# A change to a kernel

A Trainium2 kernel in raw Bass. Each change is traced through the code before it is run; then its result is given, and at the end why.

## The inputs

From the reference program:

~~~python
D_MODEL = 1024
BATCH = 1
SEQ = 512
DEPTH = 2
N_MIXERS = 2
POOL_WINDOWS = (2, 4, 8, 16)
N_POOL_GROUPS = len(POOL_WINDOWS)
POOL_GROUP_DIM = D_MODEL // N_POOL_GROUPS
HEAD_DIM = 64
N_HEADS = D_MODEL // HEAD_DIM
DIL_CONFIGS = ((128, 1), (512, 4), (2048, 16))
N_DIL_GROUPS = len(DIL_CONFIGS)
ATTN_WIDTH = N_HEADS * HEAD_DIM
QKV_WIDTH = N_DIL_GROUPS * 3 * ATTN_WIDTH
D_FF = 2816
MACARON_WEIGHT = 0.5
ALPHA = (2.0 * DEPTH) ** 0.25
BETA = (8.0 * DEPTH) ** -0.25
LN_EPS = 1e-5
MASK_VALUE = -1e30
N_A = DEPTH // 2
N_B = DEPTH - N_A
N_META = 16
A_EXPAND = 128
A_HEADS = D_MODEL // A_EXPAND
A_DV = D_MODEL // A_HEADS
A_CHUNK = 64
B_HEADS = 16
B_HDIM = D_MODEL // B_HEADS
Q_BLOCK = 128
FG_BIAS_INIT = 2.0
D_FF_2 = ((8 * D_MODEL // 3 + 63) // 64) * 64
CONV_W = 3
EPS = 1e-6
_drawn_inputs = setup_inputs
def setup_inputs(seed=0):
    out = dict(first_inputs(seed))
    for name, value in second_inputs(seed + 1).items():
        if name != "x":
            out[name + "_2"] = value
    return out
def setup_inputs(seed=0):
    import zlib
    import numpy as np
    out = dict(_drawn_inputs(seed))
    spreads = {}
    factors = {}
    for name, (base, spread) in spreads.items():
        noise = np.random.default_rng([zlib.crc32(name.encode()), seed]).standard_normal(out[name].shape)
        drawn = base * np.exp(spread * noise) if base else spread * noise
        out[name] = jnp.asarray(drawn.astype(out[name].dtype))
    for name, factor in factors.items():
        out[name] = (out[name] * factor).astype(out[name].dtype)
    return out
~~~

## The kernel

This version passes the check below. Parts that the changes do not touch are left out, as marked.

~~~python
from contextlib import ExitStack
import numpy as np
import concourse.bass as bass
from concourse import mybir
F32 = mybir.dt.float32
F32R = mybir.dt.float32r
ACT = mybir.ActivationFunctionType
ALU = mybir.AluOpType
AX_X = mybir.AxisListType.X
P = 128
D = 1024
KD = D // P
S = 512
META = 16
T = S + META
TAIL = S + 4
FF = 2816
KF = FF // P
FF2 = 2752
assert FF2 == FF - P // 2
RING = 4
AHEAD = 2
# ... lines 23 to 32 left out
HD = 64
# ... lines 34 to 37 left out
CH = 64
FG = 32
FB = 5
FOX_PIECES = (((0, 0, S),), ((1, P, T - P), (0, S, META), (4, S, META)), ((2, 2 * P, T - 2 * P), (3, 3 * P, T - 3 * P)))
FOX_SPLIT = 2 * P
# ... lines 43 to 48 stand in the diff
    sizes = [(f"ln_{what}{l}{j}", KD) for l in range(2) for j in range(3) for what in ("gain", "bias")]
    sizes += [("pool_scale", KD)]
    sizes += [(f"norm{l}{j}", KD) for l in range(2) for j in range(4)]
    sizes += [(f"conv{l}{part}{tap}", KF) for l in range(2) for part in "gv" for tap in range(3)]
# ... lines 53 to 57 left out
PARAM, N_PARAM = param_columns()
# ... lines 59 to 68 left out
def constants():
# ... lines 70 to 86 left out
    for odd in range(2):
        first = query // R4 < (80 if odd else 48)
# ... lines 89 to 99 left out
def plan():
    stages = []
    at = dict(
        u0=0,
        t0=0,
        z0=0,
        e0=0,
        h0=0,
        x0=0,
        n0=0,
        g0=0,
# ... lines 111 to 115 left out
        v0=0,
        a0=0,
# ... lines 118 to 123 stand in the diff
        held = [st["halved"] for st in stages if "halved" in st][-1:] or [0]
        stages.append(dict(kind=kind, led=max(0, lead - AHEAD), held=held[0], **at, **more))
        for key, n in counts.items():
            at[key + "0"] += n
# ... lines 128 to 131 left out
        add(kind, dict(u=units, t=KD, z=halved, e=halved * len(chunks), **sums, **more.pop("counts")),
            chunks=chunks, halved=halved, lead=lead, **more)
    def project(source, src0, chunks, coef, l, j, lead, early=0):
# ... lines 135 to 138 left out
        return dict(i=1, s=2 * KD, y=2 * KD, x=2 * KD) if outs else {}
    def project2(units, chunks, lead, tok, after, *outs, early=0):
        down("project2", units, chunks, lead, counts=dict(v=1, a=2 * KD, **inputs(*outs)), after=after, outs=outs,
             tok=tok, early=early)
    def ffn2(l, lead, tok_in, tok_out, after, *outs):
# ... lines 144 to 150 stand in the diff
    add("pool_in", dict(u=KD, t=KD, h=KD))
    add("pool_group", dict(u=2, t=KD, h=KD))
    project("h", KD, (KD,), 1.0, 0, 1, lead=4)
# ... lines 154 to 169 left out
STAGES, UNITS = plan()
def weight_stream(w):
# ... lines 172 to 175 left out
    at = 0
    def put(u):
        nonlocal at
        units[at, :, :u.shape[1]] = u
# ... lines 180 to 188 stand in the diff
            k = 0
            for kn in K_CHUNKS:
                put(d[n][:, k:k + kn])
                k += kn
    def every(m):
# ... lines 194 to 201 left out
        put(np.concatenate([two[g][e] for g in range(2) for e in range(2)], axis=1))
# ... lines 203 to 216 left out
        for part in range(4):
# ... lines 218 to 239 left out
def build(nc, wstream, xT, metaT, params, consts, out):
    with ExitStack() as ctx:
        top = [0]
        def at(name, shape, dt=F32, offset=None):
            size = -(-int(np.prod(shape[1:])) * 4 // 64) * 64
            if offset is None:
                offset = top[0]
                top[0] += size
            assert base + offset + size <= nc.sbuf_usable_end, (name, offset, size)
            return nc.alloc_sbuf_tensor_at(name, shape, dt, offset=base + offset)
        def sem(name):
            return ctx.enter_context(nc.semaphore(name))
        base = -(-nc.sbuf_base // 64) * 64
        raw = at("raw", [P, RING, KD, P])
        w_hi = at("w_hi", [P, RING, KD, P], F32R)
        w_lo = at("w_lo", [P, RING, KD, P], F32R)
        res = at("res", [P, KD, T])
# ... lines 257 to 270 left out
        pair = at("pair", [P, 2, T])
        upad2_at = top[0]
# ... lines 273 to 279 stand in the diff
        assert top[0] <= hidden0 + KF * T * 4
        top[0] = hidden0 + (KF + 2 * KD) * T * 4
        win = at("win", [P, 2, RIGHT + S])
        top[0] = mixer0
# ... lines 284 to 290 left out
        bias = at("bias", [P, 4, S])
# ... lines 292 to 298 left out
        top[0] = hidden0 + KD * T * 4
# ... lines 300 to 312 left out
        top[0] = hidden0 + (KF + KD) * T * 4
# ... lines 314 to 322 left out
        top[0] = hidden0 + KD * T * 4
# ... lines 324 to 328 left out
        top[0] = hidden0 + (KF + KD) * T * 4
# ... lines 330 to 344 left out
        ps = ctx.enter_context(nc.psum_tensor("ps", [P, 8, 512], F32))
        s_load = [sem(f"s_load{i}") for i in range(RING)]
# ... lines 347 to 349 left out
        s_hi = sem("s_hi")
        s_lo = sem("s_lo")
        s_unit = sem("s_unit")
        s_evac = sem("s_evac")
        s_silu = sem("s_silu")
        s_hhi = sem("s_hhi")
        s_hlo = sem("s_hlo")
# ... lines 357 to 363 left out
        s_nrm = sem("s_nrm")
        s_aff = sem("s_aff")
        s_scale = sem("s_scale")
        s_xhi = sem("s_xhi")
# ... lines 368 to 370 left out
        s_pad = sem("s_pad")
        s_win = sem("s_win")
# ... lines 373 to 378 stand in the diff
        s_root1 = sem("s_root1")
        s_root2 = sem("s_root2")
# ... lines 381 to 399 left out
        def psv(slot, tok=S):
            if two_banks(tok):
                return ps[:, 2 * slot:2 * slot + 2, 0:tok // 2]
            return ps[:, 2 * slot, 0:S]
        def sbv(ap, tok=S):
# ... lines 405 to 416 left out
        def beside(st, k, tile=None, split=None):
# ... lines 418 to 443 left out
        def at_start(i):
            return isinstance(i, int) and i == 0
        def follower(st):
            return STAGES[STAGES.index(st) + 1]
        def mean_bank(h):
            return 1 if h else 6
        def par_of(name, k):
            return par[:, PARAM[name] + k:PARAM[name] + k + 1]
# ... lines 452 to 457 left out
        def past(eng, s, n):
            if not (isinstance(n, int) and n < 1):
                eng.wait_ge(s, n)
# ... lines 461 to 484 left out
        def fox_maxima(p, half):
            bank = 4 if half else 6
            return ps[:, bank:bank + 2, :].rearrange("p a n -> p (a n)")
        def fox_sum(p, part, ones):
# ... lines 489 to 494 stand in the diff
            x_in = xT.rearrange("(k p) t -> p k t", p=P)
            sp.dma_start(raw[:, 0], wstream[0]).then_inc(s_load[0], 16)
            for h in range(2):
                for k in range(0, KD, 2):
                    sp.dma_start(res[:, k:k + 2, half_cols(S, h)], x_in[:, k:k + 2, h * (S // 2):(h + 1) * (S // 2)])\
                        .then_inc(s_x[h][k // 2], 16)
                    if h == 0 and k == 0:
                        sp.dma_start(raw[:, 1], wstream[1]).then_inc(s_load[1], 16)
                for u in (2, 3) if h == 0 else ():
                    sp.dma_start(raw[:, u], wstream[u]).then_inc(s_load[u], 16)
            for dst, src in ((par[:, :], params), (ident[:, :], consts[:, C_ID:C_ID + P]),
# ... lines 506 to 508 left out
                sp.dma_start(dst, src).then_inc(s_init, 16)
            whole = UNITS // RING
# ... lines 511 to 526 left out
        def _(pe):
            x_src = (x_hi, x_lo)
            h_src = (h_hi, h_lo)
            def products(bank, slot, wt, src, k, c0, n, first, last):
                hi, lo = src
# ... lines 532 to 548 left out
            def first_units(st, count, tok):
# ... lines 550 to 556 left out
                if st["kind"] == "hgrn":
                    first = groups
                ahead = (KD // 2 if st["kind"] == "glu2" else 0) if between else KD
                hi, lo = x_src
                x0 = st["x0"] - 2 * KD
                def product(h, j, k, w, x, start, stop):
                    c0, n = half_of(tok, h)
                    bank, at0 = (2 * j + h, 0) if two_banks(tok) else (2 * j, h * n)
                    return pe.matmul(ps[:, bank, at0:at0 + n], w[:, (st["u0"] + j) % RING, k, :],
                                     x[:, k, c0:c0 + n], start=start, stop=stop)
# ... lines 567 to 583 left out
                if st["t0"]:
                    pe.wait_ge(s_evac, st["t0"])
                second = [(k, j) for k in range(both) for j in range(count)] + \
                    [(k, j) for g in groups for k in range(both, KD) for j in g]
                for k, j in second:
                    if j == 0:
                        pe.wait_ge(s_xlo, x0 + KD + k + 1)
                    product(1, j, k, w_hi, hi, k == 0, False)
                    product(1, j, k, w_lo, hi, False, False)
                    m = product(1, j, k, w_hi, lo, False, k == KD - 1)
# ... lines 594 to 612 stand in the diff
                return h_src, s_hlo, st["h0"] - sum(st["chunks"])
            def begin(st, n, ks):
                src, s_in, in0 = out_source(st)
                if ks[0] == 0:
                    pe.wait_ge(s_lo, st["u0"] + n + 1)
# ... lines 618 to 622 left out
                if ks[-1] == KD - 1:
                    m.then_inc(s_unit, 1)
            def begin_high(st, n, ks):
                (hi, _), _, in0 = out_source(st)
                if ks[0] == 0:
                    pe.wait_ge(s_lo, st["u0"] + n + 1)
# ... lines 629 to 641 left out
            def project(st):
                chunks, tok, halved = st["chunks"], st["tok"], st["halved"]
                src, s_in, in0 = out_source(st)
# ... lines 645 to 979 left out
            def fox(st):
# ... lines 981 to 1060 left out
                pe.wait_ge(s_hlo, st["h0"])
# ... lines 1062 to 1069 left out
                pe.wait_ge(s_evac, nxt["t0"])
# ... lines 1071 to 1074 left out
                begin_high(nxt, 0, range(4, KD - 1))
                weigh(KD - 1, 0, (0, 1))
# ... lines 1077 to 1083 stand in the diff
                    run[st["kind"]](st)
        @block.scalar
        def _(act):
            def split(u, slot):
                if isinstance(u, int) and u >= UNITS:
                    return
                act.wait_ge(s_load[slot], (u // RING + 1) * 16 if isinstance(u, int) else (u - slot) * 4 + 16)
                if not (isinstance(u, int) and u < RING):
                    act.wait_ge(s_unit, u - RING + 1)
                act.activation(w_hi[:, slot], raw[:, slot], ACT.Copy).then_inc(s_hi, 1)
            def split_ahead(st, i, per, j, ahead=AHEAD):
                if isinstance(i, int) and i == 0 and j < st.get("led", 0):
                    return
                u = st["u0"] + per * i + j + ahead
                split(u, u % RING if isinstance(u, int) else (st["u0"] + j + ahead) % RING)
            def load_log_exp():
                act.preload_act_table_set("natural_log_exp_and_others")
            def load(st):
                split(0, 0)
                for h in range(2):
                    for k in range(KD):
                        if k % 2 == 0:
                            act.wait_ge(s_x[h][k // 2], 16)
                        act.activation(x_hi[:, k, half_cols(S, h)], res[:, k, half_cols(S, h)], ACT.Copy)\
                            .then_inc(s_xhi, 1)
                        if h == 0 and k == 1:
                            split(1, 1)
# ... lines 1111 to 1137 stand in the diff
                def square(k, h, before):
                    act.wait_ge(s_sum, st["q0"] + 1 + 2 * before)
                    c = slice(META, T) if h is None else half_cols(S, h)
                    act.activation(pair[:, 0, c], res[:, k, c], ACT.Square).then_inc(s_sq, 1)
                def mean_square(h):
                    act.wait_ge(s_stat, 4 * st["n0"] + 2 * h + 1)
                    act.activation(pair[:, 1, half_cols(S, h)], ps[:, mean_bank(h), 0:S // 2], ACT.Square)\
                        .then_inc(s_var, 1)
                def root(h):
# ... lines 1147 to 1150 left out
                    act.activation(r, r, ACT.Exp, scale=-0.5).then_inc(s_var, 1)
                def affine(h, k):
                    n = 2 * KD * st["n0"] + KD * h + k + 1
                    r = res[:, k, half_cols(S, h)]
                    bias = par_of(f"ln_bias{st['l']}{st['j']}", k)
# ... lines 1156 to 1270 left out
                def high(p):
                    act.wait_ge(A["att"], p + 1)
                    act.activation(att_hi[:, p, META:T], att[:, p, META:T], ACT.Copy).then_inc(A["hi"], 1)
# ... lines 1274 to 1308 left out
                def high(k, h):
                    act.wait_ge(s_h, h + 1)
                    act.activation(h_hi[:, bass.ds(k, 1), out].rearrange("p a t -> p (a t)"), pair[:, 1, out],
                                   ACT.Copy).then_inc(s_hhi, 1)
# ... lines 1313 to 1442 left out
            def high(st, h, k):
                act.wait_ge(s_y, st["y0"] + KD * h + k + 1)
                c = half_cols(st["tok"], h)
                act.activation(x_hi[:, k, c], mix[:, k, c], ACT.Copy).then_inc(s_xhi, 1)
# ... lines 1447 to 1508 left out
                def high(n):
                    act.wait_ge(G["og"], 2 * n + 2)
                    act.activation(h_hi[:, bass.ds(n, 1), :].rearrange("p a t -> p (a t)"), g_o[:, :], ACT.Copy)\
                        .then_inc(s_hhi, 1)
# ... lines 1513 to 1619 left out
                def high(k):
                    act.wait_ge(FX["o"], 2 * (k + 1))
                    act.activation(h_hi[:, k, :], f_o[:, k, :], ACT.Copy).then_inc(s_hhi, 1)
# ... lines 1623 to 1640 left out
            run = dict(load=load, glu=glu, project=project, pool_in=pool_in,
                       pool_group=pool_group, attend1=attend1, glu2=glu2, project2=project2,
                       renorm=renorm, hgrn=hgrn, fox_values=fox_values, fox=fox)
# ... lines 1644 to 1647 left out
        def _(dve):
            def split(u, slot):
# ... lines 1650 to 1654 left out
                dve.tensor_tensor(w_lo[:, slot], raw[:, slot], w_hi[:, slot].bitcast(F32), ALU.subtract)\
                    .then_inc(s_lo, 1)
            def split_ahead(st, i, per, j, ahead=AHEAD):
                if isinstance(i, int) and i == 0 and j < st.get("led", 0):
                    return
                u = st["u0"] + per * i + j + ahead
                split(u, u % RING if isinstance(u, int) else (st["u0"] + j + ahead) % RING)
            def load(st):
                dve.memset(eps[:, 0:1], EPS).then_inc(s_eps, 1)
                split(0, 0)
                for h in range(2):
                    for k in range(KD):
                        dve.wait_ge(s_xhi, KD * h + k + 1)
# ... lines 1668 to 1670 left out
                        if h == 0 and k == 2:
                            split(1, 1)
# ... lines 1673 to 1699 stand in the diff
                dve.tensor_tensor(g_lb[:, 2, :], l[0], l[1], ALU.max).then_inc(G["lb"], 1)
                dve.wait_ge(G["lb"], 1)
                for q in range(2):
                    dve.tensor_tensor(g_lb[:, q, :], l[q], g_lb[:, 2, :], ALU.subtract).then_inc(G["lb"], 1)
            def bounds_end():
# ... lines 1705 to 1709 left out
                dve.tensor_tensor(g_lb[:, 0, :], g_lb[:, 0, :], g_lb[:, 2, :], ALU.mult).then_inc(G["lb"], 1)
# ... lines 1711 to 1714 left out
            def project(st):
# ... lines 1716 to 1723 left out
                def take(k, h, before, taken, count):
                    c = slice(META, T) if h is None else half_cols(S, h)
                    src = psv(k % RING) if h is None else half_bank(k % RING, S, h)
                    if k < st["early"]:
                        src = ps[:, early_bank(st, k), 0:S]
# ... lines 1729 to 1763 left out
                def low(h, k):
                    c = half_cols(S, h)
                    dve.wait_ge(s_xhi, st["x0"] + KD * h + k + 1)
                    dve.scalar_tensor_tensor(out=x_lo[:, k, c], in0=res[:, k, c], scalar=par_of(bias, k),
                                             in1=x_hi[:, k, c].bitcast(F32), op0=ALU.add, op1=ALU.subtract)\
                        .then_inc(s_xlo, 1)
# ... lines 1770 to 1872 left out
                def low(n):
                    dve.wait_ge(s_hhi, st["h0"] + n + 1)
                    dve.tensor_tensor(h_lo[:, n, META:T], pair[:, n % 2, META:T], h_hi[:, n, META:T].bitcast(F32),
                                      ALU.subtract).then_inc(s_hlo, 1)
# ... lines 1877 to 1941 left out
                def low(p):
                    dve.wait_ge(A["hi"], p + 1)
                    dve.tensor_tensor(att_lo[:, p, META:T], att[:, p, META:T], att_hi[:, p, META:T].bitcast(F32),
                                      ALU.subtract).then_inc(A["lo"], 1)
# ... lines 1946 to 2023 left out
                def low(k):
                    dve.wait_ge(s_hhi, st["h0"] + k + 1)
                    h = bass.ds(k, 1)
                    dve.tensor_tensor(h_lo[:, h, out].rearrange("p a t -> p (a t)"), pair[:, 1, out],
                                      h_hi[:, h, out].rearrange("p a t -> p (a t)").bitcast(F32),
                                      ALU.subtract).then_inc(s_hlo, 1)
# ... lines 2030 to 2072 left out
                    dve.scalar_tensor_tensor(out=mix[:, k, c], in0=mix[:, k, c], scalar=par_of(st["after"], k),
                                             in1=rstd[:, c], op0=ALU.mult, op1=ALU.mult).then_inc(s_mx, 1)
# ... lines 2075 to 2095 left out
                def add(h, k, done):
                    c = half_cols(tok, h)
                    dve.wait_ge(s_mx, st["a0"] + KD * h + k + 1)
                    dve.tensor_tensor(res[:, k, c], res[:, k, c], mix[:, k, c], ALU.add).then_inc(done, 1)
# ... lines 2100 to 2197 left out
                    dve.tensor_tensor(g_atm[:, :], g_atm[:, :], g_keep[0:META, 1, 0:META], ALU.max).then_inc(G["at"], 1)
# ... lines 2199 to 2221 left out
                def low(n):
                    dve.wait_ge(s_hhi, st["h0"] + n + 1)
                    h = bass.ds(n, 1)
                    dve.tensor_tensor(h_lo[:, h, :].rearrange("p a t -> p (a t)"), g_o[:, :],
                                      h_hi[:, h, :].rearrange("p a t -> p (a t)").bitcast(F32),
                                      ALU.subtract).then_inc(s_hlo, 1)
# ... lines 2228 to 2328 left out
            def fox(st):
# ... lines 2330 to 2425 left out
                def low(k):
                    dve.wait_ge(s_hhi, st["h0"] + k + 1)
                    dve.tensor_tensor(h_lo[:, k, :], f_o[:, k, :], h_hi[:, k, :].bitcast(F32), ALU.subtract)\
                        .then_inc(s_hlo, 1)
# ... lines 2430 to 2436 left out
            run = dict(load=load, glu=glu, project=project, pool_in=pool_in,
                       pool_group=pool_group, attend1=attend1, glu2=glu2, project2=project2,
                       renorm=renorm, hgrn=hgrn, fox_values=fox_values, fox=fox)
            for st in STAGES:
                if st["kind"] in run:
                    run[st["kind"]](st)
# ... lines 2443 to 2448 stand in the diff
                pool.wait_ge(s_init, 5 * 16)
                pool.tensor_scalar(scaled[:, :], par[:, 0:2 * 3 * 2 * KD], ALPHA, None, ALU.mult).then_inc(s_res, 1)
# ... lines 2451 to 2456 stand in the diff
                        pool.tensor_scalar(res[:, k, c], res[:, k, c], ALPHA, scaled_of(bias, k), ALU.mult, ALU.add)\
                            .then_inc(s_scale, 1)
# ... lines 2459 to 2466 left out
            for n, st in enumerate(STAGES):
                if st["kind"] == "load":
                    load(st)
                if st["kind"] == "project":
                    pool.wait_ge(s_stat, 4 * st["n0"] + 4)
# ... lines 2472 to 2494 left out
    def put(name, v):
        n = -(-v.size // P)
        padded = np.zeros(n * P, np.float32)
        padded[:v.size] = v
        out[:, PARAM[name]:PARAM[name] + n] = padded.reshape(n, P).T
# ... lines 2500 to 2534 left out
~~~

## The check

Each version is built for the chip and then run in the instruction-level simulator with its race detector on. The run must end, and the outputs must be finite and agree with the reference within bounds. A version can fail by a data race, a semaphore race, a deadlock, NaN or inf, wrong values, a read of memory that it has not written, or a refusal by the build. The simulator fills memory that was never written with NaN and refuses most reads of bytes that still belong to an earlier tile.

## Change 1, to the kernel above

~~~diff
--- before.py
+++ after.py
@@ -43,6 +43,10 @@
 NEAR_AT = {1: 0, 3: T - P, 2: 2 * T - 4 * P, 4: 3 * T - 6 * P}
 NEAR_COLS = 4 * T - 10 * P
 NCH = S // CH
+HALF = S // 2
+KH = KD // 2
+QUADS = KF // 2 - 2
+PACKS = 2 * QUADS
 def param_columns():
     out = {}
     at = 0
@@ -118,6 +122,8 @@
         i0=0,
         s0=0,
         y0=0,
+        m0=0,
+        r0=0,
     )
     def add(kind, counts={}, **more):
         lead = stages[-1].get("lead", 0) if stages else 0
@@ -144,7 +150,9 @@
         add("glu2", dict(u=2 * KF - 1, t=2 * KF, c=KF, h=KF), l=l, tok=tok_in, tok_out=tok_out)
         project2(3 * KD, K_CHUNKS, lead, tok_out, after, *outs)
     def ffn1(l, j, lead):
-        add("glu", dict(u=2 * KF, t=2 * KF, g=KF, h=KF))
+        before = [st for st in stages if st["kind"] == "project"][-1:]
+        bias = f"ln_bias{before[0]['l']}{before[0]['j']}" if before else None
+        add("glu", dict(u=2 * KF, t=2 * KF, g=4, h=KF, m=PACKS, r=1), bias=bias)
         project("h", 0, K_CHUNKS, 0.5, l, j, lead)
     add("load", dict(x=2 * KD), lead=4)
     ffn1(0, 0, lead=4)
@@ -180,9 +188,15 @@
         at += 1
     def ffn(gate, up, down, whole=KF):
         g, v, d = tiles(gate), tiles(up), tiles(down)
-        for f in range(whole):
-            put(g[f])
-            put(v[f])
+        for f in range(0, KF, 2):
+            if whole == KF and 0 < f < KF - 2:
+                for part in (g, v):
+                    put(part[f])
+                    put(part[f + 1])
+                continue
+            for n in range(f, min(f + 2, whole)):
+                put(g[n])
+                put(v[n])
         if whole < KF:
             put(np.concatenate([g[whole][:, :, :P // 2], v[whole][:, :, :P // 2]], axis=2))
         for n in range(KD):
@@ -273,7 +287,17 @@
         upad2 = at("upad2", [P, 2, T + 2])
         hidden0 = top[0]
         h_hi = at("h_hi", [P, KF, T], F32R)
+        h_lo_at = top[0]
         h_lo = at("h_lo", [P, KF, T], F32R)
+        h_f = at("h_f", [P, KF, T], offset=h_lo_at)
+        top[0] = h_lo_at - (2 * 4 * KH * HALF + 4 * KH * P) * 4
+        assert top[0] >= hidden0 + 2 * T * 4
+        m_sum = at("m_sum", [P, 4, KH, P])
+        t_lo_at = top[0]
+        t_f = at("t_f", [P, 4, KH, HALF])
+        t_lo = at("t_lo", [P, 4, KH, HALF], F32R, offset=t_lo_at)
+        t_hi = at("t_hi", [P, 4, KH, HALF], F32R)
+        assert top[0] <= h_lo_at
         top[0] = hidden0 + 2 * KD * T * 4
         edge = at("edge", [P, 4, 2, EDGE])
         upad = at("upad", [P, 2, LEFT + S + RIGHT])
@@ -373,6 +397,8 @@
         A = {name: sem("s_a_" + name) for name in (
             "vtr", "val", "score", "add", "max", "turn", "top", "wide", "x", "exp", "total", "pv", "rec", "att", "hi",
             "lo")}
+        M = {name: sem("s_m_" + name) for name in (
+            "t", "thi", "tlo", "sum", "hi", "lo", "prod", "snap", "add", "silu", "mul")}
         s_mixed = sem("s_mixed")
         s_sum2 = sem("s_sum2")
         s_rst = sem("s_rst")
@@ -489,6 +515,20 @@
             at_ = FOX_SPLIT if ones and not part else 0
             n = T - FOX_SPLIT if part else FOX_SPLIT
             return ps[:, 2 + part + ones * part, at_:at_ + n]
+        def pack_of(st, i, up):
+            return st["m0"] + 2 * (i - 1) + up
+        def pack_banks(up):
+            return (3, 4, 5) if up else (0, 1, 2)
+        def pack_slot(st, step):
+            return (st["u0"] + step) % RING
+        def quad_of(st, i):
+            return st["m0"] // 2 + i - 1
+        def before_n(st):
+            return STAGES[STAGES.index(st) - 1]["n0"]
+        def tokens(half):
+            return slice(META + HALF * half, META + HALF * half + HALF)
+        def flat(ap):
+            return ap.rearrange("p a t -> p (a t)")
         block = ctx.enter_context(nc.Block())
         @block.sync
         def _(sp):
@@ -594,19 +634,79 @@
                     if k == KD - 1:
                         m.then_inc(s_unit, 1)
                 late.clear()
+            def pack(st, i, up):
+                m, u = pack_of(st, i, up), st["u0"] + 4 * i + 2 * up
+                first = isinstance(i, int) and i == 1
+                p, q, r = pack_banks(up)
+                b = quad_of(st, i)
+                done = st["t0"] + 2 + 2 * up
+                def product(bank, step, half, src, k0, c, start, stop):
+                    slot, hi, lo = pack_slot(st, step), *src
+                    for k in range(KH):
+                        for n, (w, x) in enumerate(((w_hi, hi), (w_lo, hi), (w_hi, lo))):
+                            mm = pe.matmul(ps[:, bank, 0:HALF], w[:, slot, KH * half + k, :], x[:, k0 + k, c],
+                                           start=start and k == 0 and n == 0, stop=stop and k == KH - 1 and n == 2,
+                                           skip_group_check=True)
+                    return mm
+                def combined(c):
+                    return t_hi[:, c], t_lo[:, c]
+                every = slice(0, HALF)
+                pe.wait_ge(s_lo, u + 1)
+                if first:
+                    pe.wait_ge(s_evac, done)
+                elif up:
+                    pe.wait_ge(M["mul"], 3 * b - 1)
+                else:
+                    pe.wait_ge(M["silu"], 3 * b - 1)
+                product(p, 0, 0, x_src, 0, tokens(0), True, True).then_inc(M["prod"], 1)
+                if not first:
+                    pe.wait_ge(M["add"], 3 * m - 5)
+                product(r, 0, 1, x_src, KH, tokens(0), True, True).then_inc(M["prod"], 1)
+                pe.wait_ge(M["lo"], 2 * m + 1)
+                pe.wait_ge(M["snap"], 3 * m + 1)
+                if first:
+                    pe.wait_ge(M["tlo"], 4 * st["r0"] + 2)
+                product(p, 1, 0, combined(1), 0, every, False, True).then_inc(M["prod"], 1)
+                if not first:
+                    pe.wait_ge(M["add"], 3 * m - 3)
+                product(q, 1, 1, combined(0), 0, every, True, True).then_inc(M["prod"], 1)
+                pe.wait_ge(M["lo"], 2 * m + 2)
+                pe.wait_ge(M["snap"], 3 * m + 2)
+                if first:
+                    pe.wait_ge(M["tlo"], 4 * st["r0"] + 3)
+                product(p, 2, 0, combined(2), 0, every, False, True).then_inc(M["prod"], 1)
+                pe.wait_ge(M["snap"], 3 * m + 3)
+                product(q, 2, 1, x_src, KH, tokens(1), False, True).then_inc(M["prod"], 1)
+                pe.wait_ge(s_lo, u + 2)
+                pe.wait_ge(M["add"], 3 * m + 2)
+                if first:
+                    pe.wait_ge(M["tlo"], 4 * st["r0"] + 4)
+                product(p, 3, 0, combined(3), 0, every, False, True).then_inc(s_unit, 2)
             def glu(st):
-                tok = st["tok"] if st["kind"] == "glu2" else S
+                first_units(st, RING, S)
+                def packs(i):
+                    for up in range(2):
+                        pack(st, i, up)
+                packs(1)
+                with pe.Fori(2, KF // 2 - 2) as i:
+                    packs(i)
+                packs(KF // 2 - 2)
+                i, b, m = KF // 2 - 1, quad_of(st, KF // 2 - 2), pack_of(st, KF // 2 - 2, 1)
+                free = ((M["silu"], 3 * b + 2), (M["add"], 3 * (m - 1) + 1), (M["add"], 3 * m + 3), (s_evac, st["t0"] + 4))
+                for j in range(4):
+                    pe.wait_ge(*free[j])
+                    unit(st["u0"] + 4 * i + j, pack_slot(st, j), j, S, x_src, 0, KD)
+            def glu_conv(st):
+                tok = st["tok"]
                 first_units(st, RING, tok)
-                joint = st["kind"] == "glu2"
                 def body(i, units):
                     for j in range(units):
                         u, t = st["u0"] + 4 * i + j, st["t0"] + 4 * i + j
                         pe.wait_ge(s_evac, t - RING + 1)
                         unit(u, (st["u0"] + j) % RING, j, tok, x_src, 0, KD)
-                with pe.Fori(1, KF // 2 - joint) as i:
+                with pe.Fori(1, KF // 2 - 1) as i:
                     body(i, 4)
-                if joint:
-                    body(KF // 2 - 1, 3)
+                body(KF // 2 - 1, 3)
             def out_source(st):
                 if st.get("source") == "att":
                     return (att_hi, att_lo), A["lo"], 0
@@ -1077,7 +1177,7 @@
                 weigh(KD - 1, 1, range(FB))
                 begin_low(nxt, 0, range(KD - 1))
             run = dict(glu=glu, project=project, pool_in=pool_in, pool_group=pool_group,
-                       attend1=attend1, glu2=glu, project2=project, renorm=renorm, hgrn=hgrn,
+                       attend1=attend1, glu2=glu_conv, project2=project, renorm=renorm, hgrn=hgrn,
                        fox_values=fox_values, fox=fox)
             for st in STAGES:
                 if st["kind"] in run:
@@ -1111,27 +1211,122 @@
                     for u in (2, 3) if h == 0 else ():
                         split(u, u)
             def glu(st):
-                def body(i):
-                    for f in range(2):
-                        h = st["h0"] + 2 * i + f
-                        g = st["g0"] + 2 * i + f
-                        slot = (2 * f) % RING
-                        if f == 0 or not at_start(i):
-                            split_ahead(st, i, 4, 2 * f)
-                        act.wait_ge(s_unit, st["u0"] + 4 * i + 2 * f + 1)
-                        if not (isinstance(h, int) and h < 2):
-                            act.wait_ge(s_hlo, h - 1)
-                        act.activation(pair[:, f, META:T], psv(slot), ACT.Silu).then_inc(s_silu, 1)
-                        if f == 0 and at_start(i):
-                            split(st["u0"] + RING, st["u0"] % RING)
-                        split_ahead(st, i, 4, 2 * f + 1)
-                        act.wait_ge(s_evac, st["t0"] + 4 * i + 2 * f + 2)
-                        k = 2 * i + f
-                        act.activation(h_hi[:, bass.ds(k, 1), META:T].rearrange("p a t -> p (a t)"),
-                                       pair[:, f, META:T], ACT.Copy).then_inc(s_hhi, 1)
-                body(0)
-                with act.Fori(1, KF // 2) as i:
-                    body(i)
+                last = KF // 2 - 2
+                def load_of(u, slot):
+                    act.wait_ge(s_load[slot], (u // RING + 1) * 16 if isinstance(u, int) else (u - slot) * 4 + 16)
+                def high(i, up, step):
+                    if up == 2:
+                        i, up = i + 1, 0
+                    first = isinstance(i, int) and i == 1 and up == 0
+                    if isinstance(i, int) and i > last:
+                        return high_plain(step)
+                    m, u = pack_of(st, i, up), st["u0"] + 4 * i + 2 * up
+                    slot = pack_slot(st, step)
+                    if step in (0, 3):
+                        load_of(u + step // 2 % 2, pack_slot(st, 2 * up + (step == 3)))
+                    else:
+                        act.wait_ge(M["sum"], 3 * m + 3 - (step == 1))
+                    if first:
+                        act.wait_ge(s_unit, st["u0"] + step + 1)
+                    elif step == 3:
+                        act.wait_ge(s_unit, u)
+                    else:
+                        act.wait_ge(M["prod"], 6 * (m - 1) + (2, 4, 6)[step])
+                    if step == 0:
+                        act.activation(w_hi[:, slot], raw[:, pack_slot(st, 2 * up)], ACT.Copy).then_inc(M["hi"], 1)
+                    elif step == 3:
+                        act.activation(w_hi[:, slot, 0:KH], raw[:, pack_slot(st, 2 * up + 1), KH:KD], ACT.Copy)\
+                            .then_inc(s_hi, 2)
+                    else:
+                        x = m_sum[:, 2:4] if step == 1 else m_sum[:, 0:2]
+                        act.activation(w_hi[:, slot], x.rearrange("p b k n -> p (b k) n"), ACT.Copy).then_inc(M["hi"], 1)
+                def high_plain(step):
+                    u, m = st["u0"] + 4 * (last + 1) + step, pack_of(st, last, 1)
+                    load_of(u, u % RING)
+                    if step == 3:
+                        act.wait_ge(s_unit, u - 3)
+                    else:
+                        act.wait_ge(M["prod"], 6 * m + (2, 4, 6)[step])
+                    act.activation(w_hi[:, u % RING], raw[:, u % RING], ACT.Copy).then_inc(s_hi, 1)
+                def plain_gate(i, f, g):
+                    act.wait_ge(s_unit, st["u0"] + 4 * i + 2 * f + 1)
+                    act.activation(pair[:, f, META:T], psv(2 * f), ACT.Silu).then_inc(s_silu, 1)
+                def plain_high(i, f):
+                    act.wait_ge(s_evac, st["t0"] + 4 * i + 2 * f + 2)
+                    act.activation(h_hi[:, 2 * i + f, META:T], pair[:, f, META:T], ACT.Copy).then_inc(s_hhi, 1)
+                def combined():
+                    for c in range(4):
+                        act.wait_ge(M["t"], 4 * st["r0"] + c + 1)
+                        act.activation(t_hi[:, c], t_f[:, c], ACT.Copy, scale=-1.0 if c == 1 else 1.0)\
+                            .then_inc(M["thi"], 1)
+                def packs(i):
+                    b = quad_of(st, i)
+                    start = isinstance(i, int) and i == 1
+                    for up in range(2):
+                        m = pack_of(st, i, up)
+                        p, q, r = pack_banks(up)
+                        def out(n, half):
+                            if up:
+                                return flat(h_f[:, bass.ds(2 * i + n, 1), tokens(half)])
+                            return pair[:, n, tokens(half)]
+                        def snap(order, bank, n, half):
+                            act.wait_ge(M["prod"], 6 * m + order)
+                            act.activation(out(n, half), ps[:, bank, 0:HALF], ACT.Copy).then_inc(M["snap"], 1)
+                        if not up:
+                            if start:
+                                act.wait_ge(s_hlo, st["h0"] + 1)
+                            else:
+                                act.wait_ge(M["mul"], 3 * (b - 1) + 1)
+                        snap(1, p, 0, 0)
+                        high(i, up + 1, 0)
+                        snap(3, p, 0, 1)
+                        if not up:
+                            if start:
+                                act.wait_ge(s_hlo, st["h0"] + 2)
+                            else:
+                                act.wait_ge(M["mul"], 3 * (b - 1) + 3)
+                        snap(4, q, 1, 1)
+                        high(i, up + 1, 1)
+                        high(i, up + 1, 2)
+                        if not up:
+                            act.wait_ge(M["add"], 3 * m + 3)
+                            act.activation(pair[:, 0, META:T], pair[:, 0, META:T], ACT.Silu).then_inc(M["silu"], 1)
+                        high(i, up + 1, 3)
+                        if not up:
+                            act.wait_ge(s_unit, st["u0"] + 4 * i + 2)
+                            act.activation(pair[:, 1, tokens(0)], ps[:, p, 0:HALF], ACT.Silu, scale=-1.0)\
+                                .then_inc(M["silu"], 1)
+                            act.activation(pair[:, 1, tokens(1)], pair[:, 1, tokens(1)], ACT.Silu, scale=-1.0)\
+                                .then_inc(M["silu"], 1)
+                def convert(i):
+                    act.wait_ge(M["mul"], 3 * quad_of(st, i) + 3)
+                    act.activation(h_hi[:, 2 * i:2 * i + 2, META:T], h_f[:, 2 * i:2 * i + 2, META:T], ACT.Copy)\
+                        .then_inc(s_hhi, 2)
+                combined()
+                plain_gate(0, 0, 0)
+                high(1, 0, 0)
+                plain_high(0, 0)
+                high(1, 0, 1)
+                plain_gate(0, 1, 1)
+                high(1, 0, 2)
+                plain_high(0, 1)
+                high(1, 0, 3)
+                packs(1)
+                with act.Fori(2, last) as i:
+                    packs(i)
+                packs(last)
+                end = st["u0"] + 4 * (last + 1)
+                act.wait_ge(s_unit, end)
+                for i in range(1, 5):
+                    convert(i)
+                plain_gate(last + 1, 0, 2)
+                for i in range(5, last + 1):
+                    convert(i)
+                plain_high(last + 1, 0)
+                split(end + 4, (end + 4) % RING)
+                plain_gate(last + 1, 1, 3)
+                split(end + 5, (end + 5) % RING)
+                plain_high(last + 1, 1)
             open_half = []
             def project(st):
                 chunks, full, m = st["chunks"], KD - st["halved"], st["halved"]
@@ -1673,27 +1868,191 @@
                     for u in (2, 3) if h == 0 else ():
                         split(u, u)
             def glu(st):
-                def body(i):
-                    for f in range(2):
-                        k = 2 * i + f
-                        slot = (2 * f + 1) % RING
-                        if f == 0 or not at_start(i):
-                            split_ahead(st, i, 4, 2 * f)
-                        dve.wait_ge(s_silu, st["g0"] + k + 1)
-                        dve.wait_ge(s_unit, st["u0"] + 4 * i + 2 * f + 2)
-                        dve.tensor_tensor(pair[:, f, META:T], pair[:, f, META:T], psv(slot), ALU.mult)\
-                            .then_inc(s_evac, 2)
-                        if f == 0 and at_start(i):
-                            split(st["u0"] + RING, st["u0"] % RING)
-                        split_ahead(st, i, 4, 2 * f + 1)
-                        dve.wait_ge(s_hhi, st["h0"] + k + 1)
-                        h = bass.ds(k, 1)
-                        dve.tensor_tensor(h_lo[:, h, META:T].rearrange("p a t -> p (a t)"), pair[:, f, META:T],
-                                          h_hi[:, h, META:T].rearrange("p a t -> p (a t)").bitcast(F32),
-                                          ALU.subtract).then_inc(s_hlo, 1)
-                body(0)
-                with dve.Fori(1, KF // 2) as i:
-                    body(i)
+                last = KF // 2 - 2
+                blocks = raw[:, :, :, :].rearrange("p s (b k) n -> p (s b) (k n)", b=2)
+                made = m_sum[:, :, :, :].rearrange("p b k n -> p b (k n)")
+                def combine():
+                    bias = st["bias"]
+                    t = 4 * st["r0"]
+                    def offset(k):
+                        return 0.0 if bias is None else par_of(bias, k)
+                    a, b = slice(0, KH), slice(KH, KD)
+                    if bias is None:
+                        dve.wait_ge(s_xhi, 2 * KD)
+                    else:
+                        dve.wait_ge(s_nrm, 2 * KD * (before_n(st) + 1))
+                    dve.tensor_tensor(t_f[:, 0], res[:, a, tokens(0)], res[:, a, tokens(1)], ALU.subtract)\
+                        .then_inc(M["t"], 1)
+                    dve.wait_ge(M["t"], t + 1)
+                    for k in range(KH):
+                        x = dve.scalar_tensor_tensor(out=t_f[:, 1, k], in0=t_f[:, 0, k], scalar=offset(KH + k),
+                                                     in1=res[:, KH + k, tokens(1)], op0=ALU.add, op1=ALU.add)
+                    x.then_inc(M["t"], 1)
+                    dve.wait_ge(M["t"], t + 2)
+                    for c, k0 in ((2, 0), (3, KH)):
+                        for k in range(KH):
+                            x = dve.scalar_tensor_tensor(out=t_f[:, c, k], in0=t_f[:, 1, k], scalar=offset(k0 + k),
+                                                         in1=res[:, k0 + k, tokens(0)], op0=ALU.subtract,
+                                                         op1=ALU.subtract)
+                        x.then_inc(M["t"], 1)
+                def combined_low(c):
+                    dve.wait_ge(M["thi"], 4 * st["r0"] + c + 1)
+                    hi = t_hi[:, c].bitcast(F32)
+                    if c == 1:
+                        x = dve.scalar_tensor_tensor(out=t_lo[:, c], in0=t_f[:, c], scalar=-1.0, in1=hi,
+                                                     op0=ALU.mult, op1=ALU.subtract)
+                    else:
+                        x = dve.tensor_tensor(t_lo[:, c], t_f[:, c], hi, ALU.subtract)
+                    x.then_inc(M["tlo"], 1)
+                def load_of(u, slot):
+                    dve.wait_ge(s_load[slot], (u // RING + 1) * 16 if isinstance(u, int) else (u - slot) * 4 + 16)
+                def after(i, up):
+                    return (i + 1, 0) if up == 2 else (i, up)
+                def none(i):
+                    return isinstance(i, int) and i > last
+                def sums_13(i, up):
+                    i, up = after(i, up)
+                    if none(i):
+                        return
+                    u = st["u0"] + 4 * i + 2 * up
+                    s = pack_slot(st, 2 * up)
+                    load_of(u, s)
+                    load_of(u + 1, s + 1)
+                    past(dve, M["lo"], 2 * pack_of(st, i, up))
+                    dve.tensor_tensor(made[:, 0:4:3], blocks[:, 2 * s:2 * s + 4:3],
+                                      blocks[:, 2 * s + 2:2 * s + 3].to_broadcast([P, 2, KH * P]), ALU.add)\
+                        .then_inc(M["sum"], 1)
+                def sum_2(i, up):
+                    i, up = after(i, up)
+                    if none(i):
+                        return
+                    m = pack_of(st, i, up)
+                    dve.wait_ge(M["sum"], 3 * m + 1)
+                    dve.tensor_tensor(made[:, 2], made[:, 3], blocks[:, 2 * pack_slot(st, 2 * up)], ALU.add)\
+                        .then_inc(M["sum"], 1)
+                def sum_4(i, up):
+                    i, up = after(i, up)
+                    if none(i):
+                        return
+                    m = pack_of(st, i, up)
+                    dve.wait_ge(M["sum"], 3 * m + 2)
+                    dve.tensor_tensor(made[:, 1], made[:, 2], blocks[:, 2 * pack_slot(st, 2 * up) + 1], ALU.add)\
+                        .then_inc(M["sum"], 1)
+                def low(i, up, step):
+                    i, up = after(i, up)
+                    if none(i):
+                        return low_plain(step)
+                    first = isinstance(i, int) and i == 1 and up == 0
+                    m, u = pack_of(st, i, up), st["u0"] + 4 * i + 2 * up
+                    slot = pack_slot(st, step)
+                    if first:
+                        dve.wait_ge(s_unit, st["u0"] + step + 1)
+                    elif step == 3:
+                        dve.wait_ge(s_unit, u)
+                    else:
+                        dve.wait_ge(M["prod"], 6 * (m - 1) + (2, 4, 6)[step])
+                    if step == 3:
+                        dve.wait_ge(s_hi, u + 2)
+                        dve.tensor_tensor(w_lo[:, slot, 0:KH], raw[:, pack_slot(st, 2 * up + 1), KH:KD],
+                                          w_hi[:, slot, 0:KH].bitcast(F32), ALU.subtract).then_inc(s_lo, 1)
+                        return
+                    dve.wait_ge(M["hi"], 3 * m + step + 1)
+                    if step == 0:
+                        dve.tensor_tensor(w_lo[:, slot], raw[:, pack_slot(st, 2 * up)], w_hi[:, slot].bitcast(F32),
+                                          ALU.subtract).then_inc(s_lo, 1)
+                        return
+                    x = m_sum[:, 2:4] if step == 1 else m_sum[:, 0:2]
+                    dve.tensor_tensor(w_lo[:, slot], x.rearrange("p b k n -> p (b k) n"), w_hi[:, slot].bitcast(F32),
+                                      ALU.subtract).then_inc(M["lo"], 1)
+                def low_plain(step):
+                    u, m = st["u0"] + 4 * (last + 1) + step, pack_of(st, last, 1)
+                    dve.wait_ge(s_hi, u + 1)
+                    if step == 3:
+                        dve.wait_ge(s_unit, u - 3)
+                    else:
+                        dve.wait_ge(M["prod"], 6 * m + (2, 4, 6)[step])
+                    dve.tensor_tensor(w_lo[:, u % RING], raw[:, u % RING], w_hi[:, u % RING].bitcast(F32), ALU.subtract)\
+                        .then_inc(s_lo, 1)
+                def plain_product(i, f, g):
+                    dve.wait_ge(s_silu, st["g0"] + g + 1)
+                    dve.wait_ge(s_unit, st["u0"] + 4 * i + 2 * f + 2)
+                    dve.tensor_tensor(pair[:, f, META:T], pair[:, f, META:T], psv(2 * f + 1), ALU.mult)\
+                        .then_inc(s_evac, 2)
+                def plain_low(i, f):
+                    k = 2 * i + f
+                    dve.wait_ge(s_hhi, st["h0"] + k + 1)
+                    dve.tensor_tensor(h_lo[:, k, META:T], pair[:, f, META:T], h_hi[:, k, META:T].bitcast(F32),
+                                      ALU.subtract).then_inc(s_hlo, 1)
+                def packs(i):
+                    b = quad_of(st, i)
+                    for up in range(2):
+                        m = pack_of(st, i, up)
+                        p, q, r = pack_banks(up)
+                        def tile(n, c):
+                            return flat(h_f[:, bass.ds(2 * i + n, 1), c])
+                        def add(order, snap, bank, n, half):
+                            x = tile(n, tokens(half)) if up else pair[:, n, tokens(half)]
+                            dve.wait_ge(M["prod"], 6 * m + order)
+                            dve.wait_ge(M["snap"], 3 * m + snap)
+                            dve.tensor_tensor(x, ps[:, bank, 0:HALF], x, ALU.add).then_inc(M["add"], 1)
+                        sums_13(i, up + 1)
+                        add(2, 1, r, 0, 0)
+                        sum_2(i, up + 1)
+                        sum_4(i, up + 1)
+                        low(i, up + 1, 0)
+                        add(5, 3, p, 1, 1)
+                        low(i, up + 1, 1)
+                        add(6, 2, q, 0, 1)
+                        if up:
+                            dve.wait_ge(M["add"], 3 * m + 3)
+                            dve.wait_ge(M["silu"], 3 * b + 1)
+                            h = tile(0, slice(META, T))
+                            dve.tensor_tensor(h, pair[:, 0, META:T], h, ALU.mult).then_inc(M["mul"], 1)
+                        low(i, up + 1, 2)
+                        if up:
+                            dve.wait_ge(s_unit, st["u0"] + 4 * i + 4)
+                            dve.wait_ge(M["silu"], 3 * b + 3)
+                            dve.scalar_tensor_tensor(out=tile(1, tokens(0)), in0=ps[:, p, 0:HALF], scalar=-1.0,
+                                                     in1=pair[:, 1, tokens(0)], op0=ALU.mult, op1=ALU.mult)\
+                                .then_inc(M["mul"], 1)
+                            h = tile(1, tokens(1))
+                            dve.scalar_tensor_tensor(out=h, in0=h, scalar=-1.0, in1=pair[:, 1, tokens(1)],
+                                                     op0=ALU.mult, op1=ALU.mult).then_inc(M["mul"], 1)
+                        low(i, up + 1, 3)
+                def convert(i):
+                    dve.wait_ge(s_hhi, st["h0"] + 2 * i + 2)
+                    dve.tensor_tensor(h_lo[:, 2 * i:2 * i + 2, META:T], h_f[:, 2 * i:2 * i + 2, META:T],
+                                      h_hi[:, 2 * i:2 * i + 2, META:T].bitcast(F32), ALU.subtract).then_inc(s_hlo, 2)
+                combine()
+                dve.wait_ge(M["t"], 4 * st["r0"] + 4)
+                for c in range(4):
+                    combined_low(c)
+                sums_13(1, 0)
+                sum_2(1, 0)
+                sum_4(1, 0)
+                plain_product(0, 0, 0)
+                low(1, 0, 0)
+                plain_low(0, 0)
+                low(1, 0, 1)
+                plain_product(0, 1, 1)
+                low(1, 0, 2)
+                plain_low(0, 1)
+                low(1, 0, 3)
+                packs(1)
+                with dve.Fori(2, last) as i:
+                    packs(i)
+                packs(last)
+                end = st["u0"] + 4 * (last + 1)
+                for i in range(1, 5):
+                    convert(i)
+                plain_product(last + 1, 0, 2)
+                for i in range(5, last + 1):
+                    convert(i)
+                split(end + 4, (end + 4) % RING)
+                plain_low(last + 1, 0)
+                plain_product(last + 1, 1, 3)
+                split(end + 5, (end + 5) % RING)
+                plain_low(last + 1, 1)
             one_less = 3
             def bounds_begin():
                 l = [par[:, PARAM[f"lb{q}"]:PARAM[f"lb{q}"] + KD] for q in range(2)]
@@ -2443,6 +2802,7 @@
         @block.gpsimd
         def _(pool):
             def load(st):
+                pool.wait_ge(M["t"], 4)
                 for k in range(KD):
                     pool.wait_ge(s_xlo, KD + k + 1)
                     pool.tensor_scalar(res[:, k, META:T], res[:, k, META:T], ALPHA, None, ALU.mult).then_inc(s_res, 1)
@@ -2451,6 +2811,8 @@
             def scale_residual(st):
                 bias = f"ln_bias{st['l']}{st['j']}"
                 pool.wait_ge(s_xlo, st["x0"] + 2 * KD)
+                if follower(st)["kind"] == "glu":
+                    pool.wait_ge(M["t"], 4 * follower(st)["r0"] + 4)
                 for h in range(2):
                     c = half_cols(S, h)
                     for k in range(KD):
~~~

### Trace

1. The diff, hunk by hunk.
 - Constants: `HALF`=256, `KH`=4, `QUADS`=9, `PACKS`=18. `plan()` gets counters `m0`, `r0`.
 - `ffn1`: "glu" now counts u=44, t=44, g=4, h=22, m=18, r=1, plus `bias`.
 - `ffn()`: stream order g,g,v,v for f=2..18.
 - SBUF: `h_f` over `h_lo`; `m_sum`, `t_f`/`t_lo`, `t_hi` in the tail of `h_hi`.
 - Eleven `M` semaphores and some helpers.
 - PE: `pack` on banks 0,1,2 and 3,4,5; new `glu`; the old loop becomes `glu_conv`.
 - ACT and DVE: `glu` rewritten with `high`/`low`, `snap`/`add`, `convert`, and plain first and last quads.
 - Pool: waits on `M["t"]` before scaling `res`.

2. Stream order. Quads i=1..9 are f=2,4..18, matching `0 < f < KF - 2`. f=0 and f=20 stay g,v,g,v, as `plain_gate`/`plain_product` expect (units 0,2 gates; 1,3 values). With `whole`=21 the old order is reproduced. Closed.

3. Space. `h_hi` is 22*528*4 = 46464 bytes. The overlay is (8192+2048)*4 = 40960, so it starts at `hidden0`+5504, above 2*T*4 = 4224; `h_hi[:,0:2]` is clear of it. `m_sum` 8192 + `t_f` 16384 + `t_hi` 16384 = 40960 ends exactly at `h_lo_at`. The assertions hold and 5504 is a multiple of 64.

4. Is `t_lo` over `t_f` safe? `combined_low(c)` waits `M["thi"]` c+1, so ACT has read t_f[c], and it overwrites only block c in place, after `M["t"]` reached 4. The readers of t_f[0] and t_f[1] inside `combine` are earlier. Closed.

5. Does `convert` overwrite live `m_sum` or `t_hi`? ACT first does `act.wait_ge(s_unit, end)`, end = u0+40. The last pack's `then_inc(s_unit, 2)` brings u0+38 to u0+40, and PE had waited on `M["lo"]` for the last sums. All overlay readers are done. Closed.

6. Arithmetic. With weight blocks a0,a1 (first unit) and b0,b1 (second), made3=b0+b1, made0=a0+b0, made2=made3+a0, made1=made2+a1. t0=x0h0-x0h1, t1=t0+x1h1, t2=t1-x0h0, t3=t1-x1h0, and combined(1) is negated. Bank p: a0·x0h0, then +made2·(-t1), +made0·t2, +b1·t3, which expands to -(b0·x0h0+b1·x1h0). The r add gives unit 0 half 0. Snap p(3) plus q(6) gives unit 0 half 1, and snap q(4) plus p(5) the negated unit 1 half 1. The negations are undone by `scale=-1.0` and `scalar=-1.0`. Bias enters only through `offset`, consistent with `low` adding bias to `res`. Closed.

7. PSUM order within a pack. PE adds to p after `M["snap"]` 3m+1 and again after 3m+2; the last p product waits `M["add"]` 3m+2, after DVE read p. Product q at step 2 waits snap 3m+3. Bank reuse by pack m after m-2: r waits add 3m-5 = 3(m-2)+1, q waits 3m-3 = 3(m-2)+3, p waits silu or mul 3b-1 = 3(b-1)+2, the instruction that reads p. First trip: s_evac t0+2 frees banks 0,2 and t0+4 frees 4,6. Tail units on 0,2,4,6 wait silu 3b+2, add 3(m-1)+1, add 3m+3, s_evac t0+4. Closed.

8. Weight slots. `M["prod"]` rises 6 per pack; slots 0,1,2 of the previous pack are free at 2,4,6 and slot 3 at s_unit. `high` and `low` wait for exactly those. s_hi rises 2 per pack and s_lo 1+1. For even u0, `2*s:2*s+4:3` gives (0,3) or (4,7), inside the 8 raw blocks. `m_sum` rewrites wait `past(dve, M["lo"], 2*m)`. Closed for these stages where u0 is even; the first has u0=0.

9. Can the packs stall midway? i=1: ACT snap 1 waits s_hlo h0+1, given by DVE `plain_low(0,0)`. Gate silu waits add 3m+3; DVE reaches `add(6,...)` after `low` step 1, which needs ACT `high` step 1, issued before that silu. A middle trip i=5 has b=m0/2+4: snap into pair 0 waits mul 3(b-1)+1, already made by quad 4. At i=9, `high(9,2,·)` becomes `high_plain` and its last step waits s_unit u0+40, supplied. No cycle.

10. Counts of s_evac. The stage declares `t=2 * KF` = 44. The old body gave `.then_inc(s_evac, 2)` for 22 tiles, 44 in all; the removed block took them along. In the new code the only increment in `glu` is in `plain_product`:
 `.then_inc(s_evac, 2)`, called for (0,0), (0,1), (last+1,0), (last+1,1). Total 8. Does anything in `packs` or `convert` add the other 36? Snaps raise `M["snap"]`, adds `M["add"]`, products `M["mul"]`, silu `M["silu"]`, conversions s_hhi and s_hlo. PE raises `M["prod"]` and s_unit. None raises s_evac. Lines left out are unchanged and were balanced against a glu that gave all 44.

11. Who waits on the missing counts? `plain_high(last + 1, 0)` executes `act.wait_ge(s_evac, st["t0"] + 4 * i + 2 * f + 2)` with i=10, f=0. In the first glu t0=0, so the wait is 42. Before it s_evac got 2+2 from the first quad and 2 from `plain_product(10,0)`: value 6. ACT stops there.

12. Can a later instruction lift it? DVE finishes its converts (s_hhi to 20 comes from ACT's converts, issued before), then `split(end + 4)` needs s_hi for that unit. ACT's own `split(end + 4)` stands after the blocked `plain_high`, so DVE stops there too. Even past it, `plain_low(10,0)` needs s_hhi 21 from the blocked instruction, and `plain_product(10,1)` would give only 8. PE can finish tail unit 3, then `project` needs split weights that never come. No engine can raise s_evac.

13. Remaining places. Pool's `M["t"]` waits, 4 in `load` and 4*r0+4 later, are met by `combine`, which runs before any block. s_silu gets 4 per glu, matching g=4; s_hhi and s_hlo get 2+18+2 = 22, matching h. Only s_evac disagrees with its declared count.

14. Weighing. The pack scheme's banks, slots and overlays close in steps 4 to 9. The s_evac shortfall of 36 is independent of schedule and met in the first glu: ACT waits for 42 with 6 available. The forecast is a hang in the first feed-forward block's last quad.

Verdict before the run: it deadlocks (chance of passing: 4 in 100).

### Result

The version failed with a data race.

~~~text
RaceCondition: Single-core race (core 0)
WRITE(pair_64) without proper synchronization with prior op READ(pair_64) which is DVE instruction #249, but this WRITE is only synchronized with DVE instructions through #246.
Prior Instruction I-22761 : DVE TensorTensor wait:S[s_m_silu]>=25 out=[dt.float32@h_f_68_set+9520:[[11616, 128], [1, 512]]] in=[dt.float32@pair_64_set+16:[[1056, 128], [1, 512]], dt.float32@h_f_68_set+9520:[[11616, 128], [1, 512]]] op=AluOpType.mult  update:S[s_m_mul]++1
Current Instruction I-18241 : ACT Activation wait:S[s_unit]>=41 out=[dt.float32@pair_64_set+16:[[1056, 128], [1, 512]]] in=[dt.float32@ps_set:[[4096, 128], [1, 512]], 0, 1, 0] func=ActivationFunctionType.Silu  update:S[s_silu]++1
~~~

## Trying a fix

The message's ACT write of `pair[:, 0]`, waiting `s_unit` 41, is `plain_gate(last + 1, 0, 2)` in the first glu. The prior DVE read, waiting `s_m_silu` 25 = 3*8+1, is quad 9's first `M["mul"]` product, raising that count to 25. ACT has then passed only `convert(1)` to `convert(4)`, hence `M["mul"]` 12; `convert(9)`, waiting 27, stands after the gate. Moving that gate ahead of the later converts set this off. The gate needs `M["mul"]` 3*8+1; waiting there keeps the overlap, and the second gate already follows `convert(9)`. Steps 10 and 11 also hold: `plain_high(last + 1, 0)` waits for 42 with `s_evac` at 6. Only 8 of 44 are given, so declaring 8 and waiting by plain quad fits the products.

~~~diff
--- before.py
+++ after.py
@@ -153,5 +153,5 @@
         before = [st for st in stages if st["kind"] == "project"][-1:]
         bias = f"ln_bias{before[0]['l']}{before[0]['j']}" if before else None
-        add("glu", dict(u=2 * KF, t=2 * KF, g=4, h=KF, m=PACKS, r=1), bias=bias)
+        add("glu", dict(u=2 * KF, t=8, g=4, h=KF, m=PACKS, r=1), bias=bias)
         project("h", 0, K_CHUNKS, 0.5, l, j, lead)
     add("load", dict(x=2 * KD), lead=4)
@@ -1253,5 +1253,5 @@
                     act.activation(pair[:, f, META:T], psv(2 * f), ACT.Silu).then_inc(s_silu, 1)
                 def plain_high(i, f):
-                    act.wait_ge(s_evac, st["t0"] + 4 * i + 2 * f + 2)
+                    act.wait_ge(s_evac, st["t0"] + 4 * (i > 0) + 2 * f + 2)
                     act.activation(h_hi[:, 2 * i + f, META:T], pair[:, f, META:T], ACT.Copy).then_inc(s_hhi, 1)
                 def combined():
@@ -1320,4 +1320,5 @@
                 for i in range(1, 5):
                     convert(i)
+                act.wait_ge(M["mul"], 3 * quad_of(st, last) + 1)
                 plain_gate(last + 1, 0, 2)
                 for i in range(5, last + 1):
~~~

The new wait orders the gate after the last DVE read of `pair[:, 0]`. DVE reaches that product without anything ACT issues later, so no cycle arises. With `t=8` the four plain products end exactly at the next stage's `t0`, and `plain_high` waits for 2, 4, 6 and 8. The risk is a left-out line that counts 44 evacuations, or another race in the later glu stages that the first stop hid; both look less likely than a pass. Chance of passing: 77 in 100.

The patched version passed the check.

The pass confirms both mends together; neither mend was tested alone, and the patched version was not run on a chip. The new wait cures the race and gives up the gate's chance to run before quad 9's first product. Declaring `t=8` keeps the packs' own counters. The cause's "hence `M["mul"]` 12" is too low for ACT as a whole: before quad 9's `snap(4, q, 1, 1)` it had already waited for 24, still short of 25. Nor was a gate moved: the printed change writes the tail anew, with that gate between `convert(4)` and `convert(5)`.

## Why change 1 failed

The rule is write after read across engines: a write may start only once a wait covers the other engine's last read of the same bytes. The Trainium skill's page "Trainium Architecture — The Big Picture" says that engines run in parallel and synchronize only through semaphores, so the race may also give wrong values on a chip; that was not run. Before the change, `act.wait_ge(s_hlo, h - 1)` stood ahead of each gate that reused a half of `pair`, and `s_hlo` rose only after DVE had finished with that half.

The PE wait behind the gate's `s_unit` did not replace it: `pe.wait_ge(M["add"], 3 * m + 2)` is met by the second add, with the third add and the product still to come on DVE.

The second fault's rule is that a stage's declared count must equal the increments it gives, since the `t0` of every later stage is summed from these counts. The stage's own waits must follow the increments as well: in the first glu it is the tile index in `plain_high`, not the declared count, that asks for 42.

The trace in hindsight. No step visited the tail's write `act.activation(pair[:, f, META:T], psv(2 * f), ACT.Silu)` against the quad 9 readers of `pair`. Step 9 looked at reuse of `pair` only for `snap`, in the first and a middle trip, and step 7 tested the tail units' PSUM banks but not the SBUF tile their gate fills. Comparing `plain_gate`'s single `s_unit` wait, and the mul 24 that ACT had already awaited in `packs(last)`, with the required mul 25 would have shown the gap.

Steps 10 and 11 counted correctly. By the code that hang is a second fault in the failing version, and the patched version removes it by declaring `t=8` and counting plain quads in `plain_high`. The hang without the race was not run. Step 14 is right that the shortfall is met in the first glu, but its forecast and the verdict erred in naming the hang as the way the version fails: the unordered gate stands before `plain_high(last + 1, 0)` in ACT's own program, and step 13's "Only s_evac disagrees" covered counts, not buffer reuse.

To carry over. When an unrolled tail reuses a buffer from a rewritten loop, check its first write against the last trip's readers on the other engine, with the actual counts reached by its waits. After finding a hang, still check the accesses that the blocked engine issues before it.
